# Release-order tracking of reused tiles and adjusted instruction costs in the time model that orders a manually scheduled attention kernel

A Trainium2 kernel in Tile, reviewed for correctness before it was run.

## The reference

~~~python
import jax, jax.numpy as jnp
from jax import lax
import numpy as np
D_MODEL = 2048
BATCH = 1
SEQ = 512
DEPTH = 1
DEC_BATCH = 8
DEC_SEQ = 4
PAST_LEN = 2048
PAGE_SIZE = 128
ATTN_WIDTH = D_MODEL // 2
HEAD_DIM = 64
N_HEADS = ATTN_WIDTH // HEAD_DIM
DILATED_PATTERNS = ((128, 1), (512, 4), (2048, 16))
MAX_WINDOW = max(w for w, _ in DILATED_PATTERNS)
POOL_WIDTH = D_MODEL - ATTN_WIDTH
POOL_WINDOWS = (2, 4, 8, 16)
N_POOL_GROUPS = len(POOL_WINDOWS)
POOL_GROUP_WIDTH = POOL_WIDTH // N_POOL_GROUPS
POOL_HIST = max(POOL_WINDOWS) - 1
MIX_WIDTH = ATTN_WIDTH + POOL_WIDTH
IN_WIDTH = 4 * ATTN_WIDTH + 2 * POOL_WIDTH
BLOCK = 128
EPS = 1e-6
ATTN_SCALE = HEAD_DIM ** -0.5
kernel_name = "hymba_dilated_window_pool_hybrid_step"
def rms_norm(x, g):
    xf = x.astype(jnp.float32)
    y = xf * lax.rsqrt(jnp.mean(xf * xf, axis=-1, keepdims=True) + EPS)
    return (y * g.astype(jnp.float32)).astype(x.dtype)
def project(x, g, w_in):
    b, s, _ = x.shape
    z = jnp.einsum('bsd,de->bse', rms_norm(x, g), w_in)
    cuts = [ATTN_WIDTH, 2 * ATTN_WIDTH, 3 * ATTN_WIDTH, 4 * ATTN_WIDTH, 4 * ATTN_WIDTH + POOL_WIDTH]
    q, k, v, ga, u, gp = jnp.split(z, cuts, axis=-1)
    hs = (b, s, N_HEADS, HEAD_DIM)
    return q.reshape(hs), k.reshape(hs), v.reshape(hs), ga, u, gp
def band_attention(q, k, v, window_steps):
    assert window_steps <= BLOCK
    n, m, h, dh = q.shape
    nb = m // BLOCK
    qb = q.reshape(n, nb, BLOCK, h, dh)
    kb = k.reshape(n, nb, BLOCK, h, dh)
    vb = v.reshape(n, nb, BLOCK, h, dh)
    pad = ((0, 0), (1, 0), (0, 0), (0, 0), (0, 0))
    kcat = jnp.concatenate([jnp.pad(kb, pad)[:, :-1], kb], axis=2)
    vcat = jnp.concatenate([jnp.pad(vb, pad)[:, :-1], vb], axis=2)
    s = jnp.einsum('nbqhd,nbkhd->nbhqk', qb, kcat,
                   preferred_element_type=jnp.float32) * ATTN_SCALE
    qi = jnp.arange(BLOCK)[:, None]
    ki = jnp.arange(2 * BLOCK)[None, :] - BLOCK
    dist = qi - ki
    band = (dist >= 0) & (dist <= window_steps)
    blk_start = jnp.arange(nb) * BLOCK
    valid = band[None] & ((blk_start[:, None, None] + ki[None]) >= 0)
    s = jnp.where(valid[None, :, None], s, -jnp.inf)
    lse = jax.nn.logsumexp(s, axis=-1)
    p = jnp.exp(s - lse[..., None])
    o = jnp.einsum('nbhqk,nbkhd->nbqhd', p, vcat.astype(jnp.float32))
    o = o.reshape(n, m, h, dh)
    lse = jnp.transpose(lse, (0, 1, 3, 2)).reshape(n, m, h)
    return o, lse
def combine_patterns(outs, lses):
    w = jax.nn.softmax(jnp.stack(lses, axis=0), axis=0)
    return jnp.einsum('pbsh,pbshd->bshd', w, jnp.stack(outs, axis=0))
def dilated_prompt(q, k, v):
    b, s, h, dh = q.shape
    outs, lses = [], []
    for window, d in DILATED_PATTERNS:
        span = d * BLOCK
        sp = -(-s // span) * span
        mlen = sp // d
        padw = ((0, 0), (0, sp - s), (0, 0), (0, 0))
        def to_residue(t):
            t = jnp.pad(t, padw).reshape(b, mlen, d, h, dh)
            return jnp.swapaxes(t, 1, 2).reshape(b * d, mlen, h, dh)
        o, l = band_attention(to_residue(q), to_residue(k), to_residue(v), window // d)
        o = jnp.swapaxes(o.reshape(b, d, mlen, h, dh), 1, 2).reshape(b, sp, h, dh)[:, :s]
        l = jnp.swapaxes(l.reshape(b, d, mlen, h), 1, 2).reshape(b, sp, h)[:, :s]
        outs.append(o)
        lses.append(l)
    return combine_patterns(outs, lses).astype(q.dtype)
def dilated_sample(q, k_all, v_all, buf_len):
    t = q.shape[1]
    i = jnp.arange(t)
    outs, lses = [], []
    for window, d in DILATED_PATTERNS:
        j = jnp.arange(window // d + 1)
        idx = buf_len + i[:, None] - j[None, :] * d
        valid = idx >= 0
        idx_c = jnp.clip(idx, 0)
        kg = jnp.take(k_all, idx_c, axis=1)
        vg = jnp.take(v_all, idx_c, axis=1)
        s = jnp.einsum('bthd,btjhd->bhtj', q, kg,
                       preferred_element_type=jnp.float32) * ATTN_SCALE
        s = jnp.where(valid[None, None], s, -jnp.inf)
        l = jax.nn.logsumexp(s, axis=-1)
        p = jnp.exp(s - l[..., None])
        o = jnp.einsum('bhtj,btjhd->bthd', p, vg.astype(jnp.float32))
        outs.append(o)
        lses.append(jnp.swapaxes(l, 1, 2))
    return combine_patterns(outs, lses).astype(q.dtype)
def pool_mix(u_ext, pos, w_pool, pool_scale):
    b, le, c = u_ext.shape
    L = le - POOL_HIST
    uf = u_ext.astype(jnp.float32)
    csum = jnp.concatenate([jnp.zeros((b, 1, c), jnp.float32), jnp.cumsum(uf, axis=1)], axis=1)
    cur = uf[:, POOL_HIST:]
    groups = []
    for g, w in enumerate(POOL_WINDOWS):
        sl = slice(g * POOL_GROUP_WIDTH, (g + 1) * POOL_GROUP_WIDTH)
        win_sum = (csum[:, POOL_HIST + 1:POOL_HIST + 1 + L, sl]
                   - csum[:, POOL_HIST + 1 - w:POOL_HIST + 1 - w + L, sl])
        cnt = jnp.minimum(pos + 1, w).astype(jnp.float32)[None, :, None]
        groups.append(win_sum / cnt - cur[..., sl])
    pooled = jnp.stack(groups, axis=2)
    y = jnp.einsum('blgc,gcd->blgd', pooled, w_pool.astype(jnp.float32)).reshape(b, L, c)
    return (y * pool_scale.astype(jnp.float32)).astype(u_ext.dtype)
def merge(x, attn_o, ga, pool_o, gp, w_out):
    b, s, _ = x.shape
    mix = jnp.concatenate([attn_o.reshape(b, s, ATTN_WIDTH) * jax.nn.silu(ga),
                           pool_o * jax.nn.silu(gp)], axis=-1)
    return x + jnp.einsum('bse,ed->bsd', mix, w_out)
def setup_inputs(seed: int = 0) -> dict:
    key = jax.random.key(seed)
    ks = jax.random.split(key, 12)
    buf = min(MAX_WINDOW, PAST_LEN)
    f32 = jnp.float32
    x_prompt = jax.random.normal(ks[0], (BATCH, SEQ, D_MODEL), f32)
    x_sample = jax.random.normal(ks[1], (DEC_BATCH, DEC_SEQ, D_MODEL), f32)
    cache_k = jax.random.normal(ks[2], (DEPTH, DEC_BATCH, buf, N_HEADS, HEAD_DIM), f32)
    cache_v = jax.random.normal(ks[3], (DEPTH, DEC_BATCH, buf, N_HEADS, HEAD_DIM), f32)
    state_pool = jax.random.normal(ks[4], (DEPTH, DEC_BATCH, POOL_HIST, POOL_WIDTH), f32)
    norm_g = 1.0 + 0.02 * jax.random.normal(ks[5], (DEPTH, D_MODEL), f32)
    w_in = jax.random.normal(ks[6], (DEPTH, D_MODEL, IN_WIDTH), f32) * D_MODEL ** -0.5
    w_pool = jax.random.normal(ks[7], (DEPTH, N_POOL_GROUPS, POOL_GROUP_WIDTH, POOL_GROUP_WIDTH), f32) * POOL_GROUP_WIDTH ** -0.5
    pool_scale = 1.0 + 0.02 * jax.random.normal(ks[8], (DEPTH, POOL_WIDTH), f32)
    w_out = jax.random.normal(ks[9], (DEPTH, MIX_WIDTH, D_MODEL), f32) * MIX_WIDTH ** -0.5
    final_norm_g = 1.0 + 0.02 * jax.random.normal(ks[10], (D_MODEL,), f32)
    return {"x_prompt": x_prompt, "x_sample": x_sample, "cache_k": cache_k, "cache_v": cache_v,
            "state_pool": state_pool, "norm_g": norm_g, "w_in": w_in, "w_pool": w_pool,
            "pool_scale": pool_scale, "w_out": w_out, "final_norm_g": final_norm_g}
def reference(x_prompt, x_sample, cache_k, cache_v, state_pool, norm_g, w_in, w_pool,
              pool_scale, w_out, final_norm_g):
    hp, hs = x_prompt, x_sample
    s = hp.shape[1]
    t = hs.shape[1]
    pos_p = jnp.arange(s)
    pos_s = PAST_LEN + jnp.arange(t)
    buf = cache_k.shape[2]
    keep = min(MAX_WINDOW, s)
    kp, vp, pp, ksn, vsn, psn = [], [], [], [], [], []
    for l in range(DEPTH):
        q, k, v, ga, u, gp = project(hp, norm_g[l], w_in[l])
        a = dilated_prompt(q, k, v)
        u_ext = jnp.pad(u, ((0, 0), (POOL_HIST, 0), (0, 0)))
        po = pool_mix(u_ext, pos_p, w_pool[l], pool_scale[l])
        hp = merge(hp, a, ga, po, gp, w_out[l])
        kp.append(k[:, s - keep:])
        vp.append(v[:, s - keep:])
        pp.append(u_ext[:, -POOL_HIST:])
        q, k, v, ga, u, gp = project(hs, norm_g[l], w_in[l])
        k_all = jnp.concatenate([cache_k[l].astype(k.dtype), k], axis=1)
        v_all = jnp.concatenate([cache_v[l].astype(v.dtype), v], axis=1)
        a = dilated_sample(q, k_all, v_all, buf)
        u_ext = jnp.concatenate([state_pool[l].astype(u.dtype), u], axis=1)
        po = pool_mix(u_ext, pos_s, w_pool[l], pool_scale[l])
        hs = merge(hs, a, ga, po, gp, w_out[l])
        ksn.append(k_all[:, -buf:])
        vsn.append(v_all[:, -buf:])
        psn.append(u_ext[:, -POOL_HIST:])
    y_prompt = rms_norm(hp, final_norm_g)
    y_sample = rms_norm(hs, final_norm_g)
    return (y_prompt, y_sample, jnp.stack(kp), jnp.stack(vp), jnp.stack(pp),
            jnp.stack(ksn), jnp.stack(vsn), jnp.stack(psn))
_drawn_inputs = setup_inputs
def setup_inputs(seed=0):
    import zlib
    import numpy as np
    out = dict(_drawn_inputs(seed))
    spreads = {}
    factors = {'norm_g': 2.737, 'pool_scale': 8.0, 'final_norm_g': 2.863}
    for name, (base, spread) in spreads.items():
        noise = np.random.default_rng([zlib.crc32(name.encode()), seed]).standard_normal(out[name].shape)
        drawn = base * np.exp(spread * noise) if base else spread * noise
        out[name] = __import__('jax').numpy.asarray(drawn.astype(out[name].dtype))
    for name, factor in factors.items():
        out[name] = (out[name] * factor).astype(out[name].dtype)
    return out
~~~

## The kernel before

This version passed the check below.

Parts that the change does not touch are left out, as marked.

~~~python
from contextlib import ExitStack
import numpy as np
import concourse.bass as bass
import concourse.tile as tile
from concourse import mybir
from concourse._compat import with_exitstack
F32 = mybir.dt.float32
F32R = mybir.dt.float32r
AF = mybir.ActivationFunctionType
ALU = mybir.AluOpType
AX = mybir.AxisListType
PSUM = bass.MemoryType.PSUM
DRAM = bass.MemoryType.DRAM
D = 2048
NP = 512
NB, NS = 8, 4
NT = NP + NB * NS
HALF = NT // 2
DT = D // 128
W = 1024
ROWS = 2048
EPS = 1e-6
BIG = 3.0e38
MASKED = 1.0e30
GS = 1024
KV_BUFS = 7
RAW_BUFS = 6
LATE_RAW = 5
LATE_LEAD = 8
BULK_LEAD = -2.0
MARGIN = 0.4
KV_LAG = 2.0
BULK_START = 22.0
BANK = 0.15
C_ID = 0
C_NBP = 128
C_NBS = 640
C_OH = 964
C_RC = 996
C_G = 1060
C_PS = 1076
C_N = 1084
class Clock:
    LAG = {("PE", "ACT"): 0.2, ("PE", "DVE"): 0.2, ("ACT", "DVE"): 0.14, ("ACT", "PE"): 0.2, ("ACT", "POOL"): 0.18,
           ("DVE", "ACT"): 0.12, ("DVE", "PE"): 0.17, ("DVE", "POOL"): 0.16, ("DVE", "DVE"): 0.13, ("ACT", "ACT"): 0.13,
           ("POOL", "POOL"): 0.1}
    def __init__(self):
        self.done, self.rings = {}, {}
    def pool(self, pool, bufs=1):
        return PacedPool(self, pool, bufs)
    def new(self, t, bufs):
        ring = self.rings.setdefault(t.tensor.tag, [])
        old = self.done[ring[-bufs]] if len(ring) >= bufs else ([], [])
        floor = max([e[4] for es in old for e in es], default=0.0)
        ring.append(t.tensor.name)
        self.done[t.tensor.name] = ([(0, 128, 0, 1 << 30, floor, "")], [])
    def free(self, t):
        return self.done[t.tensor.name][0][0][4]
    def next_free(self, tag, bufs):
        ring = self.rings.get(tag, [])
        old = self.done[ring[-bufs]] if len(ring) >= bufs else ([], [])
        return max([e[4] for es in old for e in es], default=0.0)
    def box(self, x):
        x = x[tuple(slice(None) for _ in x.shape)]
        t = x.tensor
        name = t.name
        pitch = x.ap[0][0]
        p, lo = divmod(x.offset, pitch)
        return name, (p, p + x.ap[0][1], lo, lo + 1 + sum((n - 1) * s for s, n in x.ap[1:]))
    def ready(self, who, ins, outs):
        t = 0.0
        for aps, kinds in ((ins, 1), (outs, 2)):
            for x in aps:
                name, (p, q, lo, hi) = self.box(x)
                for k in range(kinds):
                    for e in self.done[name][k]:
                        if e[0] < q and p < e[1] and e[2] < hi and lo < e[3]:
                            lag = 0.2 if e[5] and e[5] != who and k == 0 else 0.08
                            if e[5] == who:
                                lag = 0.0 if k or kinds == 2 else self.LAG.get((who, who), 0.0)
                            else:
                                lag = self.LAG.get((e[5], who), 0.07) if e[5] else 0.0
                            t = max(t, e[4] + lag)
        return t
    def note(self, who, ins, outs, t):
        for aps, k in ((ins, 1), (outs, 0)):
            for x in aps:
                name, (p, q, lo, hi) = self.box(x)
                es = self.done[name][k]
                es[:] = [e for e in es if not (p <= e[0] and e[1] <= q and lo <= e[2] and e[3] <= hi)]
                es.append((p, q, lo, hi, t, who))
                if not k:
                    rs = self.done[name][1]
                    rs[:] = [e for e in rs if not (p <= e[0] and e[1] <= q and lo <= e[2] and e[3] <= hi)]
def _is_tile(x):
    return hasattr(x, "shape") and getattr(x, "space", None) is not None and x.space != DRAM
class PacedPool:
    def __init__(self, clock, pool, bufs):
        self.clock, self.tiles, self.bufs = clock, pool, bufs
    def tile(self, *args, **kw):
        t = self.tiles.tile(*args, **kw)
        self.clock.new(t, kw.get("bufs", self.bufs))
        return t
class Paced:
    def __init__(self, who, eng, clock, cost):
        self.who, self.eng, self.clock, self.cost, self.t = who, eng, clock, cost, 0.0
    def __getattr__(self, name):
        f = getattr(self.eng, name)
        def call(*args, **kw):
            aps = [x for x in list(args) + list(kw.values()) if _is_tile(x)]
            outs = [aps[0]]
            if name == "tensor_tensor_reduce":
                outs.append(aps[-1])
            if "accum_out" in kw:
                outs.append(kw["accum_out"])
            ins = [x for x in aps if not any(x is o for o in outs)]
            start = max(self.t, self.clock.ready(self.who, ins, outs))
            self.t = start + self.cost(name, args, kw)
            self.clock.note(self.who, ins, outs, self.t)
            return f(*args, **kw)
        return call
class PacedDma:
    def __init__(self, clock):
        self.clock, self.t, self.issue, self.desc, self.lanes = clock, 1.5, {}, 0.0, []
    def start(self, eng, out, in_, after=0.5):
        outs, ins = [x for x in (out,) if _is_tile(x)], [x for x in (in_,) if _is_tile(x)]
        at = max(self.issue.get(id(eng), after), after, self.clock.ready("DMA", ins, outs))
        if len(self.lanes) >= 8:
            at = max(at, self.lanes[-8])
        self.issue[id(eng)] = at + 0.05
        self.desc = max(self.desc, at) + 0.5
        n = 4.0
        for d in out.shape:
            n *= d
        run = out.shape[-1] * 4
        self.t = max(self.t, self.desc + 0.7) + n / (280e3 if run <= 1024 else 310e3 if run <= 4096 else 390e3)
        self.lanes.append(self.t + 0.9)
        self.clock.note("DMA", ins, outs, self.t + 0.9)
        eng.dma_start(out, in_)
        return self.t + 0.9
def _free(ap):
    n = 1
    for d in ap.shape[1:]:
        n *= d
    return n
def _pe_cost(name, args, kw):
    n = _free(args[0])
    if name == "transpose":
        return 0.11
    if args[1].dtype == F32R:
        return 0.006 + max(n, 256) / 2264
    t = 4 * max(n, 64) / 2400
    return t / 4 if kw.get("tile_position") is not None else t / (2 if args[1].shape[-1] == 64 else 1)
def _dve_cost(name, args, kw):
    n = _free(args[1] if name == "tensor_reduce" else args[0])
    fast = name in ("tensor_scalar", "tensor_copy") and args[1].space != PSUM
    return 0.07 + n / (1920 if fast else 960) + (0.06 if name == "tensor_scalar" else 0.0)
def _act_cost(name, args, kw):
    t = _free(args[0]) / 1200 + (0.052 if args[1].space == PSUM else 0.094)
    if not isinstance(kw.get("scale", 1.0), float):
        t += 0.094
    return t + (0.094 if "accum_out" in kw else 0.0) + (0.094 if "bias" in kw else 0.0)
def _pool_cost(name, args, kw):
    return 0.08 + _free(args[0]) / 448
@with_exitstack
def kernel_body(ctx: ExitStack, tc: tile.TileContext, xT, xtok, ck, cv, stT, w_in, w_pool, w_out,
                           cst, fg, y, kpT, vpT, ppT, ks, vs, psT):
    nc = tc.nc
    clock = Clock()
    pe = Paced("PE", nc.tensor, clock, _pe_cost)
    act = Paced("ACT", nc.scalar, clock, _act_cost)
    dve = Paced("DVE", nc.vector, clock, _dve_cost)
    pool = Paced("POOL", nc.gpsimd, clock, _pool_cost)
    dma = PacedDma(clock)
    ctx.enter_context(tc.manual_schedule())
    per = clock.pool(ctx.enter_context(tc.tile_pool(name="per", bufs=1)), 1)
    wp = clock.pool(ctx.enter_context(tc.tile_pool(name="wp", bufs=1)), 1)
    late = ExitStack()
    ctx.enter_context(late)
    at = clock.pool(late.enter_context(tc.tile_pool(name="at", bufs=1)), 1)
    sa = clock.pool(late.enter_context(tc.tile_pool(name="sa", bufs=1)), 1)
    pm = clock.pool(ctx.enter_context(tc.tile_pool(name="pm", bufs=4, space=PSUM)), 4)
    px = clock.pool(ctx.enter_context(tc.tile_pool(name="px", bufs=2, space=PSUM)), 2)
    po = clock.pool(ctx.enter_context(tc.tile_pool(name="po", bufs=1, space=PSUM)), 1)
    limit = {"aux": 2, "O": 1, "OS": 1, "mm": 2, "zr": 2, "sil": 2, "e": 1, "qS": 2, "kHH": 2, "kL": 2, "vt": 1,
             "PT": 3, "sc": 2, "chain": 1, "P": 4, "tmp": 2, "US": 1, "hist": 2, "ov": 1, "kv": KV_BUFS, "kvx": 1}
    taken = dict.fromkeys(limit, 0)
    def room(tag, n=1):
        return lambda: taken[tag] + n <= limit[tag]
    def hold(tag, n=1):
        if not room(tag, n)():
            yield room(tag, n)
        taken[tag] += n
    def give(tag, n=1):
        taken[tag] -= n
        assert taken[tag] >= 0, tag
    def bank(shape=(128, 512)):
        yield from hold("aux")
        b = px.tile(list(shape), F32, name="aux", bufs=2)
        yield from vacant(b)
        return b
    def vacant(t):
        free = clock.free(t)
        if free + BANK > pe.t:
            yield lambda: pe.t > free + BANK
    def slot(tag, dt=F32):
        yield from hold(tag)
        return at.tile([128, NT], dt, name=tag, tag=tag, bufs=limit[tag])
    tasks, fillers, steady = [], [], []
    def spawn(gen, delay=0.0):
        tasks.append([pe.t + delay, gen])
    def resume(t):
        try:
# ... lines 214 to 220 left out
    def tick():
        for t in list(tasks):
            if due(t) and not resume(t):
                tasks.remove(t)
        if fillers and steady:
            kv_advance()
        for t in list(fillers):
            n = 0
            while n < 4 and due(t):
                n += 1
                if not resume(t):
                    fillers.remove(t)
                    break
    def after(*engines):
        t = max(e.t for e in engines) + MARGIN
        return lambda: pe.t >= t
    def idle(e, slack=0.2):
        return lambda: e.t <= pe.t + slack
    c = per.tile([128, C_N], F32, name="cst")
# ... lines 240 to 249 left out
    for kind, i in order:
        src += [w_in[base[kind] + i, :, a * GS:(a + 1) * GS] for a in range(gpe)]
    n_in = len(src)
    for cc in range(4):
        src += [w_out[cc, :, a * GS:(a + 1) * GS] for a in range(8192 // GS)]
    raw, wH, wL = {}, {}, {}
    fin = []
    def w_load(n):
        if n < len(src) and n not in raw:
            if n < n_in or (n - n_in) % (RAW_BUFS + LATE_RAW) < RAW_BUFS:
                raw[n] = wp.tile([128, GS], F32, name="raw", bufs=RAW_BUFS)
            else:
                raw[n] = fin[0].tile([128, GS], F32, name="raw2", bufs=LATE_RAW)
            if n not in (0, 2):
                dma.start(nc.sync, raw[n], src[n])
    def w_part(n, k):
        h = slice(GS // 2 * k, GS // 2 * (k + 1))
        dma.start(nc.sync, raw[n][:, h], src[n][:, h])
    def w_split(n, halves=(0, 1)):
        gh = GS // 2
        if n < len(src) and n not in wH:
            if n in (1, 3):
                t = [per.tile([128, gh], F32R, name="w0", tag=f"mixA{2 * n - 2 + k}") for k in range(4)]
                wH[n], wL[n] = t[:2], t[2:]
            else:
                old = n < n_in or (n - n_in) % 3 < 2
                h = (wp if old else fin[0]).tile([128, GS], F32R, name="wH" if old else "wH2", bufs=1 + old)
                l = (wp if old else fin[0]).tile([128, GS], F32R, name="wL" if old else "wL2", bufs=1 + old)
                two = slice(0, gh), slice(gh, GS)
                wH[n], wL[n] = [h[:, s] for s in two], [l[:, s] for s in two]
                if n not in (0, 2):
                    act.activation(h, raw[n], AF.Copy)
                    dve.tensor_tensor(l, raw[n], h.bitcast(F32), ALU.subtract)
# ... lines 283 to 289 left out
    xH = [per.tile([128, NT], F32R, name=f"xH{d}") for d in range(DT)]
    xL = [per.tile([128, NT], F32R, name=f"xL{d}") for d in range(DT)]
    sums = [at.tile([128, NT], F32, name="acc", tag="sil", bufs=2) for _ in range(2)]
    rstd = per.tile([128, NT], F32, name="rstd")
    xr = {}
    early = ["PT"] * 3 + ["qS"] * 2 + ["kHH"] * 2 + ["kL", "vt"] + ["zr"] * 2
    def x_load(d):
        if d < len(early):
            xr[d] = at.tile([128, NT], F32, name="xr", tag=early[d], bufs=limit[early[d]])
        elif d == len(early):
            xr[d] = per.tile([128, NS, 256], F32, name="kvx", tag="mixP01").rearrange("p a b -> p (a b)")[:, :NT]
        else:
            xr[d] = sa.tile([128, NS, 256], F32, name="kv", bufs=KV_BUFS).rearrange("p a b -> p (a b)")[:, :NT]
        dma.start(nc.sync, xr[d], xT[:, d, :])
    def x_split(d):
        act.activation(xH[d], xr[d], AF.Copy, scale=gcol[:, d:d + 1])
        dve.scalar_tensor_tensor(xL[d], xr[d], gcol[:, d:d + 1], xH[d].bitcast(F32), ALU.mult, ALU.subtract)
        k = d % 2
        sq = sums[k] if d < 2 else per.tile([128, NT], F32, name="sq", tag=f"mixP{2 + d % 6}")
        act.activation(sq, xr[d], AF.Square)
        if d >= 2:
            squares.append((k, sq))
    squares = []
    def x_sum():
        while squares:
            k, sq = squares.pop(0)
            dve.tensor_tensor(sums[k], sums[k], sq, ALU.add)
    ones = per.tile([128, 1], F32, name="ones")
    pool.memset(ones, 1.0)
    exph = per.tile([128, 1], F32, name="exph")
    pool.memset(exph, -0.5)
    zero = per.tile([128, 1], F32, name="zero")
    pool.memset(zero, 0.0)
    def pow_rstd(dst, s, n):
        pool.tensor_scalar(dst, s, 1.0 / D, EPS, op0=ALU.mult, op1=ALU.add)
        pool.tensor_tensor(dst, dst, exph[:n].to_broadcast(list(dst.shape)), ALU.pow)
    def rstd_rows():
        yield after(dve, pool)
# ... lines 328 to 330 left out
            for k in range(2):
                pe.matmul(b[:n, t:t + 1], sums[k][:, 128 * t:128 * t + n], ones, start=(k == 0), stop=(k == 1))
        r5 = per.tile([128, 5], F32, name="r5")
        dve.memset(r5, 1.0)
        dve.tensor_copy(r5[:, 0:4], b[:, 0:4])
        dve.tensor_copy(r5[:32, 4:5], b[:32, 4:5])
        give("aux")
        pow_rstd(r5, r5, 128)
        yield after(pool)
        yield 1.5
        b = yield from bank()
        for t in range(4):
            pe.transpose(b[:, 128 * t:128 * t + 128], r5[:, t:t + 1].to_broadcast([128, 128]), ident)
        dve.tensor_copy(rstd[:, 0:512], b)
        give("aux")
        b = yield from bank()
        pe.transpose(b[:, 0:32], r5[:32, 4:5].to_broadcast([32, 128]), ident[:32, :32])
        dve.tensor_copy(rstd[:, 512:544], b[:, 0:32])
        give("aux")
        normed.append(1)
    normed = []
    mixA = {}
    mixP = {}
    spare = {"P": (2, 3, 4, 5), "tmp": (6, 7)}
    used = {"P": 0, "tmp": 0}
    def lent(name):
        k = spare[name][used[name] % len(spare[name])]
        used[name] += 1
        return per.tile([128, NT], F32, name=name, tag=f"mixP{k}")[:, :NP]
    mixS = per.tile([128, 16, 32], F32, name="mixS")
    oh = per.tile([128, 32], F32R, name="oh")
    PA = per.tile([128, 412], F32, name="PA")
# ... lines 363 to 365 left out
    qms = [sa.tile([128, 256], F32R, name=f"qm{k}", bufs=1) for k in range(2)]
    for t in qms:
        act.activation(t, PA[:, :256], AF.Copy)
    def quad(Q):
        if Q not in qd:
            if Q % 2 == 0:
                fresh[0] = sa.tile([128, 256], F32, name="kvnew", bufs=2)
            o = 64 * (Q % 2)
            qd[Q] = dict(q=qms[Q % 2], k=fresh[0][o:o + 32], v=fresh[0][o + 32:o + 64],
                         sil=sa.tile([128, 2, 32], F32, name="silS", bufs=3), ready=set())
        return qd[Q]
    fresh = [None]
    def scaled(ps, by=None, tag="zr"):
        if not normed:
            yield lambda: normed
        z = yield from slot(tag)
        for h in range(2):
            s = slice(h * HALF, (h + 1) * HALF)
            if by is None:
                dve.tensor_tensor(z[:, s], ps[h], rstd[:, s], ALU.mult)
            else:
# ... lines 387 to 394 left out
    def ev_q(p, ps):
# ... lines 396 to 400 left out
        yield after(pe)
        if Q > 1 and Q - 2 not in softened:
            yield lambda: Q - 2 in softened
        qm = quad(Q)["q"]
        cols = slice(128 * a, 128 * a + 128)
        act.activation(qm[0:32, cols], b, AF.Copy)
        yield after(act)
        dve.tensor_tensor(qm[32:64, cols], b, qm[0:32, cols].bitcast(F32), ALU.subtract)
        give("aux")
        if a == 1:
            quad(Q)["ready"].add("q")
        st = []
        for s in range(2):
            o, n = 64 * s, 64 - 64 * s
            t = yield from slot("qS", F32R)
            act.activation(t[o:o + 64, :NP], z[o:o + 64, :NP], AF.Copy)
            st.append(t)
        yield after(act)
        for s in range(2):
# ... lines 420 to 424 left out
    def ev_k(p, ps):
        z = yield from scaled(ps)
        yield after(dve)
        Q, a = divmod(p, 2)
        b = yield from sample_rows(z)
        yield after(pe)
        dve.tensor_copy(quad(Q)["k"][:, 128 * a:128 * a + 128], b)
        give("aux")
        if a == 1:
            yield after(dve)
            quad(Q)["ready"].add("k")
            kv_new()
            dma.start(nc.sync, ks[:, 2044:2048, 256 * Q:256 * Q + 256], quad(Q)["k"])
        st = []
        for s in range(2):
# ... lines 440 to 442 left out
            dve.tensor_copy(t[n:n + 64, :NP], z[o:o + 64, :NP])
            st.append(t)
        kL = []
        for s in range(2):
            kL.append((yield from slot("kL", F32R)))
        yield after(act)
        for s in range(2):
# ... lines 450 to 459 left out
    def ev_v(p, ps):
        z = yield from scaled(ps)
        yield after(dve)
        Q, a = divmod(p, 2)
        b = yield from sample_rows(z)
        yield after(pe)
        dve.tensor_copy(quad(Q)["v"][:, 128 * a:128 * a + 128], b)
        give("aux")
        vt = yield from slot("vt")
        b = yield from bank()
        for j in range(4):
            pe.transpose(b[:, 128 * j:128 * j + 128], z[:, 128 * j:128 * j + 128], ident)
        yield after(pe)
        act.activation(vt[:, :NP], b, AF.Copy)
        give("aux")
        dma.start(nc.sync, vpT[128 * p:128 * p + 128, :], z[:, :NP])
        give("zr")
        yield after(act)
        pr[p]["vt"] = vt
        if a == 1:
            quad(Q)["ready"].add("v")
            kv_new()
            dma.start(nc.sync, vs[:, 2044:2048, 256 * Q:256 * Q + 256], quad(Q)["v"])
    def silu(ps):
        z = yield from scaled(ps, 0.5, "sil")
        yield after(dve)
        for h in range(2):
            s = slice(h * HALF, (h + 1) * HALF)
            yield from hold("e")
            e = at.tile([128, HALF], F32, name="e", bufs=1)
# ... lines 490 to 502 left out
    def prompt_scores(p):
        st = pr[p]
        for i in range(4):
# ... lines 506 to 508 left out
            for s in range(2):
                yield from hold("P")
                S = yield from bank()
# ... lines 512 to 516 left out
                    give("kL")
                yield after(pe)
                P = lent("P")
                n = at.tile([128, 4], F32, name="n", bufs=6)
                dve.tensor_tensor_reduce(P[:, :nk], S[:, :nk], c[:, C_NBP + NP - nk:C_NBP + NP], 1.0, BIG,
                                         ALU.add, ALU.min, n[:, 0:1])
                give("aux")
                Ps.append(P)
                ns.append(n)
                yield after(dve)
                act.activation(P[:, :nk], P[:, :nk], AF.Exp, bias=n[:, 0:1], scale=-1.0, accum_out=n[:, 1:2])
            for s in range(2):
                if s == 1:
                    yield after(act)
                dve.reciprocal(ns[s][:, 2:3], ns[s][:, 1:2])
                dve.tensor_scalar(Ps[s][:, :nk], Ps[s][:, :nk], ns[s][:, 2:3], None, op0=ALU.mult)
            yield after(dve)
            st["P"][i] = Ps
    def prompt_values(p):
        st = pr[p]
        for i in range(4):
            nk = 128 * (i + 1)
            qs = slice(128 * i, 128 * i + 128)
            yield lambda: i in st["P"]
            Ps = st["P"].pop(i)
            PTs = []
            for s in range(2):
                PT = yield from slot("PT")
                T = yield from bank()
                for j in range(i + 1):
                    pe.transpose(T[:, 128 * j:128 * j + 128], Ps[s][:, 128 * j:128 * j + 128], ident)
                give("P")
                yield after(pe)
                act.activation(PT[:, :nk], T[:, :nk], AF.Copy)
                give("aux")
                PTs.append(PT)
            yield after(act)
            if "vt" not in st:
                yield lambda: "vt" in st
            if i == 0:
                yield from hold("O")
                O = po.tile([128, NP], F32, name="O")
# ... lines 559 to 568 left out
        mixA[p] = per.tile([128, NP], F32, name=f"mixA{p}")
        dve.tensor_tensor(mixA[p], O, st["sil"][:, :NP], ALU.mult)
        give("O")
        give("sil")
        done.add(p)
    done = set()
    units = [(0, 0, b) for b in range(NB)]
    for Q in range(3):
        units.append((Q + 1, 0, 0))
        for b in range(NB):
            units.append((Q, 1, b))
            if b + 1 < NB:
                units.append((Q + 1, 0, b + 1))
    units += [(3, 1, b) for b in range(NB)]
    parts = [u + (h,) for u in units for h in ((2, 0, 1) if u[2] % 4 == 0 else (0, 1))]
# ... lines 584 to 586 left out
    kv_time = {}
    kv_tag = {}
    kv_key = {}
    lend_over = []
    def kv_next():
        return "kvx" if taken["kvx"] == 0 and not lend_over else "kv"
    def kv_done(*ns):
        for n in ns:
            give(kv_tag.pop(n))
    def kv_load(n):
        Q, kv, b, h = parts[n]
        cache = (ck, cv)[kv]
        cols = slice(256 * Q, 256 * Q + 256)
        tag = kv_next()
        taken[tag] += 1
        kv_tag[n] = tag
        if tag == "kvx":
            t = per.tile([128, NS, 256], F32, name="kvx", tag="mixP01")
        else:
            t = sa.tile([128, NS, 256], F32, name="kv", bufs=KV_BUFS)
        if h == 0:
            src = cache[b, 0:1536, cols].rearrange("(a r) e -> a r e", r=16)[:, 0:4, :]
        elif h == 1:
            src = cache[b, 1536:1920, cols].rearrange("(a r) e -> a r e", r=4)
        else:
            src = cache[b:b + 4, 1920:2048, cols].rearrange("b r e -> r b e")
        kv_key[tag] = t.tensor.tag
        kv_time[n] = dma.start(nc.sync, t if h == 2 else t[0:96], src)
        kvt[n] = t
    def kv_new():
        while kv_state[2] < kv_state[0]:
            n = kv_state[2]
            Q, kv, b, h = parts[n]
            if Q not in qd or "kv"[kv] not in qd[Q]["ready"]:
                break
            if h == 1:
                r = qd[Q]["kv"[kv]]
                kv_time[n] = dma.start(nc.sync, kvt[n][96:100], r[4 * b:4 * b + 4, None, :].to_broadcast([4, NS, 256]))
            kv_state[2] += 1
    def kv_advance():
        while kv_state[0] < len(parts) and taken[kv_next()] < limit[kv_next()]:
            tag = kv_next()
            if tag in kv_key and pe.t + 0.2 < clock.next_free(kv_key[tag], limit[tag]):
                break
            kv_load(kv_state[0])
# ... lines 632 to 636 left out
    def query_rows(Q, b, i):
        if not oh_there:
            dve.tensor_copy(oh, c[:, C_OH:C_OH + 32])
            oh_there.append(1)
        B = yield from bank((128, 2, 256))
        for i2 in range(2):
# ... lines 643 to 646 left out
    def sample_all():
        pieces = []
        def reduce_last(keep=0):
            while len(pieces) > keep:
                dve.tensor_reduce(*pieces.pop(0), AX.X, ALU.add)
                give("tmp")
        for Q, kv, b in units:
            n = at_part[Q, kv, b, 0]
            nc4 = at_part[Q, kv, b - b % 4, 2]
            last = b % 4 == 3
            def here():
                return kv_state[2] > n + 1 and pe.t > kv_time[n + 1] + KV_LAG
            if kv == 0:
                yield ready(Q, "q")
                yield ready(Q, "k")
                if b == 0:
                    SCs[Q] = sa.tile([128, 3, 128], F32, name="SC", bufs=1)
                yield here
                tA, tB, tC = kvt.pop(n), kvt.pop(n + 1), kvt[nc4]
                for i in (0, 2):
                    B = yield from query_rows(Q, b, i)
                    while pieces:
                        yield idle(dve)
                        reduce_last(len(pieces) - 1)
                    yield after(pe)
                    for seg, nr, t in ((0, 96, tA), (1, 100, tB), (2, 128, tC)):
# ... lines 673 to 676 left out
                        yield from hold("tmp")
                        tmp = lent("tmp").rearrange("p (i e) -> p i e", i=2)
                        kt = t[:, b % 4, None, :].to_broadcast([128, 2, 256]) if seg == 2 else t[:nr, i:i + 2]
                        dve.tensor_tensor(tmp[:nr], kt, B[:nr], ALU.mult)
                        lo = 16 * b + 4 * i
                        pieces.append((SCs[Q][:nr, seg, lo:lo + 8], tmp[:nr].rearrange("p i (h d) -> p (i h) d", d=64)))
                    give("aux")
                kv_done(n, n + 1, *([nc4] if last else []))
                if b == NB - 1:
                    while pieces:
                        yield idle(dve)
                        reduce_last(len(pieces) - 1)
                    spawn(sample_softmax(Q))
                    yield lambda: Q in softened
            else:
# ... lines 692 to 694 left out
                yield here
                tA, tB = kvt.pop(n), kvt.pop(n + 1)
                if b % 4 == 0:
                    tC = kvt.pop(nc4)
                    yield from hold("ov")
                    C = yield from bank((128, 256))
                    for j in range(4):
                        lo = 256 + 16 * (b + j)
                        pe.matmul(C[32 * j:32 * j + 32], PA[:, lo:lo + 32], tC[:, j], start=True, stop=True,
                                  skip_group_check=True, tile_position=(0, 32 * j))
                    kv_done(nc4)
                    spawn(sample_near(Q, b, C))
                if b % 2 == 0:
                    yield from hold("OS")
                    O = po.tile([128, 2, 256], F32, name="OS", bufs=1)
                    yield from vacant(O)
                Ob = O[:, b % 2]
                for seg, t, nr, m in ((0, tA, 96, 32), (1, tB, 100, 4)):
                    for i in range(NS):
                        lo = 128 * seg + 16 * b + 4 * i
                        pe.matmul(Ob[32 * i:32 * i + m], PA[:nr, lo:lo + m], t[:nr, i], start=(seg == 0),
                                  stop=(seg == 1), skip_group_check=True, tile_position=(0, 32 * i))
                kv_done(n, n + 1)
                if b % 2 == 1:
# ... lines 719 to 721 left out
    def sample_softmax(Q):
        SC = SCs.pop(Q)
        yield after(dve)
        T = yield from bank()
# ... lines 726 to 729 left out
        softened.add(Q)
        yield after(pe)
        yield from hold("tmp")
        sb = lent("tmp")[:, :324]
        n = at.tile([128, 4], F32, name="n", bufs=6)
        dve.tensor_tensor_reduce(sb, T[:, :324], c[:, C_NBS:C_NBS + 324], 1.0, BIG, ALU.add, ALU.min, n[:, 0:1])
        give("aux")
        yield after(dve)
        act.activation(sb, sb, AF.Exp, bias=n[:, 0:1], scale=-1.0, accum_out=n[:, 1:2])
        yield after(act)
        dve.reciprocal(n[:, 2:3], n[:, 1:2])
        dve.tensor_scalar(sb, sb, n[:, 2:3], None, op0=ALU.mult)
        yield after(dve)
        T = yield from bank()
# ... lines 744 to 746 left out
            lo += nr
        give("tmp")
        yield after(pe)
        act.activation(PA[:96, 0:128], T[:96, 0:128], AF.Copy)
        act.activation(PA[:100, 128:256], T[:100, 128:256], AF.Copy)
        act.activation(PA[:, 256:384], T[:, 256:384], AF.Copy)
        give("aux")
        yield after(act)
        sampled.add(Q)
    near = set()
    def sample_near(Q, b4, C):
        yield after(pe)
        ov = sa.tile([128, 256], F32, name="ov", bufs=1)
        act.activation(ov, C, AF.Copy)
        give("aux")
        yield after(act)
        T = yield from bank()
        for k in range(2):
            pe.transpose(T[:, 128 * k:128 * k + 128], ov[:, 128 * k:128 * k + 128], ident)
        give("ov")
        yield after(pe)
        for s in range(2):
            lo = 64 * s
            Tb = T[lo:lo + 64, s:s + 255]
            dve.tensor_copy(mixS[lo:lo + 64, 2 * Q:2 * Q + 2, 4 * b4:4 * b4 + 16].rearrange("p k (j i) -> p k j i", i=NS),
                            bass.AP(tensor=Tb.tensor, offset=Tb.offset, ap=[Tb.ap[0], [130, 2], [32, 4], [4, 4]]))
        give("aux")
        near.add((Q, b4))
    def sample_out(Q, b2, O):
        yield lambda: (Q, b2 - b2 % 4) in near
        yield after(pe)
        T = yield from bank()
        for m in range(2):
            yield from hold("ov")
            ov = sa.tile([128, 256], F32, name="ov", bufs=1)
# ... lines 782 to 789 left out
        for s in range(2):
            lo = 64 * s
            at8 = slice(4 * b2, 4 * b2 + 8)
            o = mixS[lo:lo + 64, 2 * Q:2 * Q + 2, at8].rearrange("p k (m i) -> p k m i", i=NS)
            Tb = T[lo:lo + 64, s:s + 511]
            dve.tensor_tensor(o, bass.AP(tensor=Tb.tensor, offset=Tb.offset,
                                         ap=[Tb.ap[0], [130, 2], [256, 2], [32, 4]]), o, ALU.add)
        give("aux")
        for s in range(2):
            lo = 64 * s
            o = mixS[lo:lo + 64, 2 * Q:2 * Q + 2, at8]
            dve.tensor_tensor(o, o, qd[Q]["sil"][lo:lo + 64, :, at8], ALU.mult)
    pg = {}
    hist = {}
    def ev_u(cb, ps):
# ... lines 805 to 810 left out
        hist = at.tile([128, NB, 15], F32, name="hist", bufs=2)
        dma.start(nc.sync, hist.rearrange("p b t -> p (b t)"), stT[:, 120 * cb:120 * cb + 120])
        yield from hold("chain")
        U = yield from slot("qS")
        yield from hold("US")
        US = sa.tile([128, NB, 19], F32, name="US", bufs=1)
# ... lines 817 to 827 left out
        st = at.tile([128, NB, 15], F32, name="hist", bufs=2)
# ... lines 829 to 834 left out
        for part in range(3):
# ... lines 836 to 841 left out
            for k in range(g + 1):
# ... lines 843 to 846 left out
                if part < 2:
                    yield from hold("sc")
                    b = at.tile([128, hw + 16], F32, name="sc", bufs=2)[:, :n]
# ... lines 850 to 852 left out
                else:
                    b = sa.tile([128, NB, 19], F32, name="bS", bufs=2)
# ... lines 855 to 859 left out
            if part == 0:
                f = at.tile([128, 16], F32, name="fix", bufs=1)
# ... lines 862 to 873 left out
        give("kL")
        pg.setdefault(g, []).append((pH, pL))
        if cb % 2 == 0:
            if landed > pe.t:
# ... lines 878 to 885 left out
    def pool_out(cb, sil):
        g, d = divmod(cb, 2)
        yield lambda: len(pg.get(g, [])) == 2 and (g, "w") in pg
        yield after(dve)
        h, l = pg[g, "w"]
        yield from hold("mm")
        ps = [pm.tile([128, 512], F32, name="mm", bufs=4)[:, :HALF] for _ in range(2)]
# ... lines 893 to 904 left out
        if cb in spare["P"]:
            yield lambda: 7 in done
        elif cb in spare["tmp"]:
            yield lambda: 3 in sampled
        sc = c[:, C_PS + cb:C_PS + cb + 1]
        if cb == 0:
            lend_over.append(1)
            yield lambda: taken["kvx"] == 0
            m01 = per.tile([128, 2, NP], F32, name="mixP01", tag="mixP01")
            mixP[0], mixP[1] = m01[:, 0], m01[:, 1]
        elif cb > 1:
            mixP[cb] = per.tile([128, NT], F32, name=f"mixP{cb}", tag=f"mixP{cb}")[:, :NP]
# ... lines 917 to 928 left out
    for b in range(NB):
        for a in range(pieces):
            for s_, d_ in ((ck, ks), (cv, vs)):
                to, of = (t[b].rearrange("r e -> (r e)")[o + a * size:o + (a + 1) * size].rearrange("(p n) -> p n", p=16)
                          for t, o in ((d_, 0), (s_, NS * W)))
                bulk.append((to, of))
    bulk_n = [0]
    bulk_t = [0.0]
    def bulk_some(n=1):
        for _ in range(n):
            if bulk_n[0] < len(bulk):
                dma.start(nc.sync, *bulk[bulk_n[0]])
                bulk_n[0] += 1
    mixH, mixL = {}, {}
    def mix_split(e, k):
        m = mixA[e] if e < 8 else mixP[e - 8]
        mixH[e] = per.tile([128, NT], F32R, name=f"xH{k}")
        mixL[e] = per.tile([128, NT], F32R, name=f"xL{k}")
# ... lines 947 to 971 left out
    def banks(eb):
        if eb == 2:
            tags = ("O", "OS")
            wait_for(lambda: room("O")() and room("OS")())
            ps = [po.tile([128, 512], F32, name=t, bufs=1)[:, :HALF] for t in tags]
        else:
            tags = ("mm",)
            wait_for(room("mm"))
            ps = [pm.tile([128, 512], F32, name="mm", bufs=4)[:, :HALF] for _ in range(2)]
# ... lines 981 to 1043 left out
    fo = clock.pool(ctx.enter_context(tc.tile_pool(name="fin", bufs=1)), 1)
# ... lines 1045 to 1047 left out
    def acc_tile():
        p, name, bufs = banks8[accs[0] % 8]
        accs[0] += 1
        return p.tile([128, 512], F32, name=name, bufs=bufs)
    xt = [fo.tile([128, D], F32, name=f"xt{t}") for t in range(4)]
# ... lines 1053 to 1055 left out
    ss = fo.tile([128, 5, 4], F32, name="ss")
    rf = fo.tile([128, 5, 2], F32, name="rf")
# ... lines 1058 to 1061 left out
    for cc in range(4):
# ... lines 1063 to 1082 left out
        def squares_of(t):
            nr = rows[t]
            junk = fo.tile([128, 512], F32, name="junk")
# ... lines 1086 to 1105 left out
        for e in range(16):
# ... lines 1107 to 1113 left out
            if cc == 0:
                if e < 4:
                    dma.start(nc.sync, *late_loads[e])
                elif e < 12:
                    j = (e - 4) % 4
                    m = per.tile([128, 512], F32, name=f"fin{e}", tag=f"mixA{e - 4}")
# ... lines 1120 to 1177 left out
_OUTS = [("y", (NT, D)), ("kpT", (W, NP)), ("vpT", (W, NP)), ("ppT", (128, 120)), ("ks", (NB, ROWS, W)),
         ("vs", (NB, ROWS, W)), ("psT", (128, 960))]
def kernel(**inputs):
# ... lines 1181 to 1203 left out
    for name, v in ins.items():
        v = np.ascontiguousarray(v)
        arrays[f"in_{name}_dram"] = v
        args.append(nc.dram_tensor(f"in_{name}_dram", v.shape, _mybir.dt.from_np(v.dtype), kind="ExternalInput").ap())
    for name, shape in _OUTS:
        args.append(nc.dram_tensor(f"out_{name}_dram", shape, _mybir.dt.float32, kind="ExternalOutput").ap())
# ... lines 1210 to 1224 left out
~~~

## The change

The kernel is emitted in an order chosen by a small time model of the engines. The change makes that model closer to the machine: a new tile is assumed to inherit the slot of the tile released first, rather than the slot of the tile allocated `bufs` tiles ago. PSUM `aux` banks and cache tiles therefore report their release through `drop` and `kv_done`. A few per-instruction costs (small matmuls, `tensor_tensor_reduce`, activations with `accum_out`) are raised as well, so that work is interleaved with fewer stalls.

~~~diff
--- before.py
+++ after.py
@@ -44,22 +44,29 @@
     LAG = {("PE", "ACT"): 0.2, ("PE", "DVE"): 0.2, ("ACT", "DVE"): 0.14, ("ACT", "PE"): 0.2, ("ACT", "POOL"): 0.18,
            ("DVE", "ACT"): 0.12, ("DVE", "PE"): 0.17, ("DVE", "POOL"): 0.16, ("DVE", "DVE"): 0.13, ("ACT", "ACT"): 0.13,
            ("POOL", "POOL"): 0.1}
     def __init__(self):
-        self.done, self.rings = {}, {}
+        self.done, self.rings, self.gone = {}, {}, {}
     def pool(self, pool, bufs=1):
         return PacedPool(self, pool, bufs)
     def new(self, t, bufs):
         ring = self.rings.setdefault(t.tensor.tag, [])
-        old = self.done[ring[-bufs]] if len(ring) >= bufs else ([], [])
-        floor = max([e[4] for es in old for e in es], default=0.0)
+        floor = self.next_free(t.tensor.tag, bufs)
+        gone = self.gone.get(t.tensor.tag)
+        if gone and len(ring) >= bufs:
+            gone.pop(0)
         ring.append(t.tensor.name)
         self.done[t.tensor.name] = ([(0, 128, 0, 1 << 30, floor, "")], [])
     def free(self, t):
         return self.done[t.tensor.name][0][0][4]
+    def release(self, t):
+        self.gone.setdefault(t.tensor.tag, []).append(t.tensor.name)
     def next_free(self, tag, bufs):
         ring = self.rings.get(tag, [])
-        old = self.done[ring[-bufs]] if len(ring) >= bufs else ([], [])
+        if len(ring) < bufs:
+            return 0.0
+        gone = self.gone.get(tag)
+        old = self.done[gone[0] if gone else ring[-bufs]]
         return max([e[4] for es in old for e in es], default=0.0)
     def box(self, x):
         x = x[tuple(slice(None) for _ in x.shape)]
         t = x.tensor
@@ -149,18 +156,21 @@
         return 0.11
     if args[1].dtype == F32R:
         return 0.006 + max(n, 256) / 2264
     t = 4 * max(n, 64) / 2400
-    return t / 4 if kw.get("tile_position") is not None else t / (2 if args[1].shape[-1] == 64 else 1)
+    if kw.get("tile_position") is not None:
+        return 0.03 + t / 4
+    return 0.03 + t / 2 if args[1].shape[-1] == 64 else t
 def _dve_cost(name, args, kw):
     n = _free(args[1] if name == "tensor_reduce" else args[0])
     fast = name in ("tensor_scalar", "tensor_copy") and args[1].space != PSUM
-    return 0.07 + n / (1920 if fast else 960) + (0.06 if name == "tensor_scalar" else 0.0)
+    t = {"tensor_scalar": 0.06, "tensor_tensor_reduce": 0.08}.get(name, 0.0)
+    return 0.07 + n / (1920 if fast else 960) + t
 def _act_cost(name, args, kw):
     t = _free(args[0]) / 1200 + (0.052 if args[1].space == PSUM else 0.094)
     if not isinstance(kw.get("scale", 1.0), float):
         t += 0.094
-    return t + (0.094 if "accum_out" in kw else 0.0) + (0.094 if "bias" in kw else 0.0)
+    return t + (0.187 if "accum_out" in kw else 0.0) + (0.094 if "bias" in kw else 0.0)
 def _pool_cost(name, args, kw):
     return 0.08 + _free(args[0]) / 448
 @with_exitstack
 def kernel_body(ctx: ExitStack, tc: tile.TileContext, xT, xtok, ck, cv, stT, w_in, w_pool, w_out,
@@ -198,8 +208,11 @@
         yield from hold("aux")
         b = px.tile(list(shape), F32, name="aux", bufs=2)
         yield from vacant(b)
         return b
+    def drop(b):
+        give("aux")
+        clock.release(b)
     def vacant(t):
         free = clock.free(t)
         if free + BANK > pe.t:
             yield lambda: pe.t > free + BANK
@@ -306,8 +319,10 @@
         dve.scalar_tensor_tensor(xL[d], xr[d], gcol[:, d:d + 1], xH[d].bitcast(F32), ALU.mult, ALU.subtract)
         k = d % 2
         sq = sums[k] if d < 2 else per.tile([128, NT], F32, name="sq", tag=f"mixP{2 + d % 6}")
         act.activation(sq, xr[d], AF.Square)
+        if d > len(early):
+            clock.release(xr[d])
         if d >= 2:
             squares.append((k, sq))
     squares = []
     def x_sum():
@@ -333,21 +348,21 @@
         r5 = per.tile([128, 5], F32, name="r5")
         dve.memset(r5, 1.0)
         dve.tensor_copy(r5[:, 0:4], b[:, 0:4])
         dve.tensor_copy(r5[:32, 4:5], b[:32, 4:5])
-        give("aux")
+        drop(b)
         pow_rstd(r5, r5, 128)
         yield after(pool)
         yield 1.5
         b = yield from bank()
         for t in range(4):
             pe.transpose(b[:, 128 * t:128 * t + 128], r5[:, t:t + 1].to_broadcast([128, 128]), ident)
         dve.tensor_copy(rstd[:, 0:512], b)
-        give("aux")
+        drop(b)
         b = yield from bank()
         pe.transpose(b[:, 0:32], r5[:32, 4:5].to_broadcast([32, 128]), ident[:32, :32])
         dve.tensor_copy(rstd[:, 512:544], b[:, 0:32])
-        give("aux")
+        drop(b)
         normed.append(1)
     normed = []
     mixA = {}
     mixP = {}
@@ -405,9 +420,9 @@
         cols = slice(128 * a, 128 * a + 128)
         act.activation(qm[0:32, cols], b, AF.Copy)
         yield after(act)
         dve.tensor_tensor(qm[32:64, cols], b, qm[0:32, cols].bitcast(F32), ALU.subtract)
-        give("aux")
+        drop(b)
         if a == 1:
             quad(Q)["ready"].add("q")
         st = []
         for s in range(2):
@@ -428,9 +443,9 @@
         Q, a = divmod(p, 2)
         b = yield from sample_rows(z)
         yield after(pe)
         dve.tensor_copy(quad(Q)["k"][:, 128 * a:128 * a + 128], b)
-        give("aux")
+        drop(b)
         if a == 1:
             yield after(dve)
             quad(Q)["ready"].add("k")
             kv_new()
@@ -463,16 +478,16 @@
         Q, a = divmod(p, 2)
         b = yield from sample_rows(z)
         yield after(pe)
         dve.tensor_copy(quad(Q)["v"][:, 128 * a:128 * a + 128], b)
-        give("aux")
+        drop(b)
         vt = yield from slot("vt")
         b = yield from bank()
         for j in range(4):
             pe.transpose(b[:, 128 * j:128 * j + 128], z[:, 128 * j:128 * j + 128], ident)
         yield after(pe)
         act.activation(vt[:, :NP], b, AF.Copy)
-        give("aux")
+        drop(b)
         dma.start(nc.sync, vpT[128 * p:128 * p + 128, :], z[:, :NP])
         give("zr")
         yield after(act)
         pr[p]["vt"] = vt
@@ -519,9 +534,9 @@
                 P = lent("P")
                 n = at.tile([128, 4], F32, name="n", bufs=6)
                 dve.tensor_tensor_reduce(P[:, :nk], S[:, :nk], c[:, C_NBP + NP - nk:C_NBP + NP], 1.0, BIG,
                                          ALU.add, ALU.min, n[:, 0:1])
-                give("aux")
+                drop(S)
                 Ps.append(P)
                 ns.append(n)
                 yield after(dve)
                 act.activation(P[:, :nk], P[:, :nk], AF.Exp, bias=n[:, 0:1], scale=-1.0, accum_out=n[:, 1:2])
@@ -547,9 +562,9 @@
                     pe.transpose(T[:, 128 * j:128 * j + 128], Ps[s][:, 128 * j:128 * j + 128], ident)
                 give("P")
                 yield after(pe)
                 act.activation(PT[:, :nk], T[:, :nk], AF.Copy)
-                give("aux")
+                drop(T)
                 PTs.append(PT)
             yield after(act)
             if "vt" not in st:
                 yield lambda: "vt" in st
@@ -591,16 +606,18 @@
     def kv_next():
         return "kvx" if taken["kvx"] == 0 and not lend_over else "kv"
     def kv_done(*ns):
         for n in ns:
-            give(kv_tag.pop(n))
+            tag, t = kv_tag.pop(n)
+            give(tag)
+            if tag == "kv":
+                clock.release(t)
     def kv_load(n):
         Q, kv, b, h = parts[n]
         cache = (ck, cv)[kv]
         cols = slice(256 * Q, 256 * Q + 256)
         tag = kv_next()
         taken[tag] += 1
-        kv_tag[n] = tag
         if tag == "kvx":
             t = per.tile([128, NS, 256], F32, name="kvx", tag="mixP01")
         else:
             t = sa.tile([128, NS, 256], F32, name="kv", bufs=KV_BUFS)
@@ -609,8 +626,9 @@
         elif h == 1:
             src = cache[b, 1536:1920, cols].rearrange("(a r) e -> a r e", r=4)
         else:
             src = cache[b:b + 4, 1920:2048, cols].rearrange("b r e -> r b e")
+        kv_tag[n] = tag, t
         kv_key[tag] = t.tensor.tag
         kv_time[n] = dma.start(nc.sync, t if h == 2 else t[0:96], src)
         kvt[n] = t
     def kv_new():
@@ -679,9 +697,9 @@
                         kt = t[:, b % 4, None, :].to_broadcast([128, 2, 256]) if seg == 2 else t[:nr, i:i + 2]
                         dve.tensor_tensor(tmp[:nr], kt, B[:nr], ALU.mult)
                         lo = 16 * b + 4 * i
                         pieces.append((SCs[Q][:nr, seg, lo:lo + 8], tmp[:nr].rearrange("p i (h d) -> p (i h) d", d=64)))
-                    give("aux")
+                    drop(B)
                 kv_done(n, n + 1, *([nc4] if last else []))
                 if b == NB - 1:
                     while pieces:
                         yield idle(dve)
@@ -732,9 +750,9 @@
         yield from hold("tmp")
         sb = lent("tmp")[:, :324]
         n = at.tile([128, 4], F32, name="n", bufs=6)
         dve.tensor_tensor_reduce(sb, T[:, :324], c[:, C_NBS:C_NBS + 324], 1.0, BIG, ALU.add, ALU.min, n[:, 0:1])
-        give("aux")
+        drop(T)
         yield after(dve)
         act.activation(sb, sb, AF.Exp, bias=n[:, 0:1], scale=-1.0, accum_out=n[:, 1:2])
         yield after(act)
         dve.reciprocal(n[:, 2:3], n[:, 1:2])
@@ -749,17 +767,17 @@
         yield after(pe)
         act.activation(PA[:96, 0:128], T[:96, 0:128], AF.Copy)
         act.activation(PA[:100, 128:256], T[:100, 128:256], AF.Copy)
         act.activation(PA[:, 256:384], T[:, 256:384], AF.Copy)
-        give("aux")
+        drop(T)
         yield after(act)
         sampled.add(Q)
     near = set()
     def sample_near(Q, b4, C):
         yield after(pe)
         ov = sa.tile([128, 256], F32, name="ov", bufs=1)
         act.activation(ov, C, AF.Copy)
-        give("aux")
+        drop(C)
         yield after(act)
         T = yield from bank()
         for k in range(2):
             pe.transpose(T[:, 128 * k:128 * k + 128], ov[:, 128 * k:128 * k + 128], ident)
@@ -769,9 +787,9 @@
             lo = 64 * s
             Tb = T[lo:lo + 64, s:s + 255]
             dve.tensor_copy(mixS[lo:lo + 64, 2 * Q:2 * Q + 2, 4 * b4:4 * b4 + 16].rearrange("p k (j i) -> p k j i", i=NS),
                             bass.AP(tensor=Tb.tensor, offset=Tb.offset, ap=[Tb.ap[0], [130, 2], [32, 4], [4, 4]]))
-        give("aux")
+        drop(T)
         near.add((Q, b4))
     def sample_out(Q, b2, O):
         yield lambda: (Q, b2 - b2 % 4) in near
         yield after(pe)
@@ -793,9 +811,9 @@
             o = mixS[lo:lo + 64, 2 * Q:2 * Q + 2, at8].rearrange("p k (m i) -> p k m i", i=NS)
             Tb = T[lo:lo + 64, s:s + 511]
             dve.tensor_tensor(o, bass.AP(tensor=Tb.tensor, offset=Tb.offset,
                                          ap=[Tb.ap[0], [130, 2], [256, 2], [32, 4]]), o, ALU.add)
-        give("aux")
+        drop(T)
         for s in range(2):
             lo = 64 * s
             o = mixS[lo:lo + 64, 2 * Q:2 * Q + 2, at8]
             dve.tensor_tensor(o, o, qd[Q]["sil"][lo:lo + 64, :, at8], ALU.mult)
~~~

## The check

The check is the build for the chip, then a run in the instruction-level simulator with its race detector on. The run must end, and the outputs must be finite and agree with the reference within bounds. The ways it can end:

A. it passes
B. a data race: two accesses to the same memory (SBUF, PSUM or DRAM) that nothing orders, a PSUM bank conflict among them
C. a semaphore race: a wait that different increments can meet, or an increment or clear that is not ordered with a wait and can change what the wait sees
D. deadlock or hang: instructions wait on each other for ever, whether the build finds the cycle, the simulator stops, or the run times out
E. NaN or inf turns up in an output or on the way
F. wrong values: finite, but they differ from the reference by more than the check allows
G. a read of memory that was never written or still holds another tile's data, or an access out of bounds
H. the build refuses the kernel: no space, an operand or instruction that the hardware rules do not allow, or a check of the builder such as low-precision accumulation
I. the chip stops the program with an error

## The review, before the run

**What the change can reach.** Every edit is in `Clock`, the cost functions, or bookkeeping around `give`. No operand, shape, dtype, tile size, `bufs` count or DMA address changes. Semaphores come from Tile, so data dependencies follow the emitted order. The change can fail through a Python error, a slot reused before its last access is emitted, or a hand-kept ordering that the new times upset.

**Python bookkeeping.**
- `drop(b)` performs the same `give("aux")` at the same place, so `taken["aux"]` is unchanged and stays at most 2.
- `release` reads `t.tensor.tag` and `t.tensor.name`. Slices and rearranged views already go through `box`, which reads `x.tensor.name`, the key that `ready` and `note` look up in `done`. Every released tile came from a `PacedPool`, so `self.done[gone[0]]` exists.
- `kv_tag[n] = tag, t` moves below the allocation, and `kv_done` unpacks the pair. `kvx` is excluded from release and keeps the ring rule.
- `new` computes the floor before popping. It pops only when `len(ring) >= bufs`, the same condition under which `next_free` consults `gone`.
- For `aux`, the first two tiles pop nothing, and each later one pops one entry or falls back to `ring[-bufs]`. A leftover bare `give("aux")`, or later accumulators taken without release, only use that fallback.
- For `kv`, x tiles 12 to 15 fill four of the seven ring places, and `d > len(early)` (11) releases exactly those four. The next three loads find the ring short. The fourth takes `gone[0]`.
- The conditional in `_pe_cost` parses as `(0.03 + t / 2) if ... else t`, which is valid.

**Slots.** Each `drop` follows the last access of its bank: S and the softmax T after `tensor_tensor_reduce`, C after the copy to `ov`, B after the last multiply. `kv_done` follows the last matmul or multiply on the tile. The deferred reductions in `pieces` read `tmp`, not the cache tile. A cache load emitted earlier still comes after its predecessor's last reader in program order, so no cycle arises.

**Rotating loans.** `lent` rotates over one-buffer tags, so it needs first-in, first-out returns.
- `sample_all` empties `pieces` before spawning `sample_softmax`.
- The softmax task's `after(pe)` deadline is set before the next unit's query matmuls, so it takes its `tmp` first.
- The next unit then takes the other slot. It must not reduce and take again while the softmax still holds the first. The lines deciding that are not shown; the costs move by about 0.1 µs, so the pattern should not change.

**Least trusted place: `PA`.** It is a single buffer. The unit order is ..., (Q,1,6), (Q+1,0,7), (Q,1,7). The softmax for Q+1 is spawned before the last value unit of Q has read `PA`, and no visible line makes `act.activation(PA[:96, 0:128], ...)` wait for that unit.
- If the copy were emitted first, Q's last batch would use the wrong probabilities: finite and wrong.
- After `softened.add(Q)`, the softmax still needs four engine passes, a bank, and several 0.4 µs margins. That is roughly 3 to 4 µs before it writes `PA`.
- The value unit needs only its cache tiles. They were prefetched during (Q+1,0,7), which costs about 12 × 0.6 = 7 µs on VectorE.
- The new costs lengthen the softmax side (`tensor_tensor_reduce` +0.08, `accum_out` +0.093). Earlier reuse of cache slots brings the tiles sooner. Both move in the safe direction.

**PSUM and DRAM.** Bank counts and accumulation flags are untouched. Tile orders same-bank accesses of two engines within a tile. The cache tail writes (`2044:2048`) and the bulk copies cover disjoint rows.

**Numerics and initialisation.** The arithmetic is identical, and `PA` is still initialised through code outside the change. Waits on `pe.t` against a floor have the same form as before and remain finite.

Chances: A 0.80, B 0.02, C 0.01, D 0.06, E 0.01, F 0.05, G 0.02, H 0.02, I 0.01.

Forecast: A

## The result

The version passed the check. It also gave the right result on a Trainium2 chip.

## Which parts matter

Each of these was run through the same check:

- the change without its part at lines 337 to 432 (from `give("aux")`) of the kernel before: passed the check

## Why

**What the change can alter.** `Clock` puts no wait into the kernel. Its times decide when a suspended task resumes, and so the order in which instructions are written. Operands, shapes, `bufs`, addresses and accumulation flags stay as they were in the version that passed.

**Aux banks.** `drop` does the old `give("aux")` at the old place and then records the release. Each visible `drop` follows the last access of its bank: `drop(S)` stands after `tensor_tensor_reduce`, and `drop(b)` in `ev_q` after the subtraction that reads `b`. Another task can take the bank only at a `yield`, and none stands between. A slip would be moving `drop(b)` in `ev_q` above `yield after(act)`. A new bank could then be first written before the old one's last read was emitted, and the old slot might never come free (not run).

**The release list.** `new` computes the floor before it pops, and pops only under `len(ring) >= bufs`. With `limit["aux"]` at 2, after n earlier tiles from `bank` at most one is unreleased when the next is made. If every site reports, at least n − 1 releases have been recorded against n − 2 pops, so an entry exists. Where a site does not report, the list can run empty, and `gone[0] if gone else ring[-bufs]` then falls back to the old rule; while the list holds an entry, the oldest recorded release of another tile is used instead. Either way only an estimate changes.

The run with a part left out bears on this. Without the five `drop` calls from line 337 to line 432 (three in `rstd_rows`, one each in `ev_q` and `ev_k`), the version still passed. Complete reporting from those sites is therefore not needed for correct results. Popping inside `next_free` would have been a slip, since `kv_advance` calls it as a query; the estimates would drift (not run).

**Cache tiles.** `kv_tag[n] = tag, t` is set after the tile exists, and `kv_done` unpacks the pair. `kv_done` follows the last multiply or matmul on the tile, and the deferred `pieces` read `tmp`. The list `early` has 11 entries and d = 11 takes `mixP01`, so d = 12 to 15 use the `kv` ring. `if d > len(early)` releases exactly those four. Keeping `give(kv_tag.pop(n))` would have looked up a tuple in `taken` and failed at build (not run).

**Order kept by hand.** `PA` has one buffer. Unit (Q+1,0,7) comes just before (Q,1,7), so the softmax of Q+1 is spawned before the last value unit of Q has read `PA`. No printed line ties `act.activation(PA[:96, 0:128], ...)` to that unit. By the cost model, the softmax needs about 3 to 4 µs of passes and margins after `softened.add(Q)`. In the printed lines the value unit with b = 7 waits only on its own tiles (`yield here`; three lines before it are left out), and the preceding unit occupies VectorE for about 7 µs. A swap would have given finite wrong values. The passing comparison and the right result on the chip show that no harmful swap happened.

`lent("tmp")` rotates over two one-buffer slots and needs returns in the order of loans. The printed lines do not fully prove that either.

**Not settled.** The evidence does not tell whether a left-out line guards `PA` or `tmp`, or only the times do. No run isolates the cost changes, the cache releases or the other `drop` sites. Nothing printed shows whether the new model made the kernel faster.

## On a chip

The version also gave the right result on a Trainium2 chip, which a simulator pass alone would have left open. By the code, the emission order is fixed at build, so a cost in `Clock` that differs from the chip affects how long engines wait, not what is computed. No timing is shown, so whether the raised costs match the hardware stays open.

## The review in hindsight

The forecast of A was right. The deciding step was to see that every edit is in "`Clock`, the cost functions, or bookkeeping around `give`", so that what could go wrong was a Python error or the emission order. The review then checked the release points and the pop condition. Its remark that a site left without a release "only use[s] that fallback" fits the run without the five sites, which passed, though the fallback is taken only while the list is empty.

It named `PA` as the least trusted place and worked the margin out: 6 multiplies and 6 reductions of 512 elements at about 0.6 µs each, against 3 to 4 µs for the softmax. The first figure follows from the cost functions; the second also counts the `MARGIN` waits and a few left-out lines.

One step was softer than it reads. "Both move in the safe direction" is an argument from time, and "Earlier reuse of cache slots brings the tiles sooner" was not derived from counted releases. Likewise, the softmax taking its `tmp` first rests on deadlines in the model, not on a wait in the printed code. The review did say that the deciding lines for `tmp` were not shown. The pass supports the conclusion without proving these two steps.

## What to carry to other kernels

When a change touches only the time model that orders a manually scheduled kernel, check two things: that each buffer is handed back after its last access is emitted, and that any single-buffered tile rewritten by another task has an ordering that does not rest on estimated times. The release record feeds only estimates and was forgiving here: the version without five of its release calls, with each `give` kept, still passed. A pass shows that the emitted order was right, not that every margin is guarded by a line of code.
